# A change to a kernel

A Trainium2 kernel in Tile for eight cores. Each change is traced through the code before it is run; then its result is given, and at the end why.

## The inputs

From the reference program:

~~~python
D_MODEL = 1024
BATCH = 1
SEQ = 2048
DEPTH = 1
CHUNK = 64
N_LEFT_CHUNKS = 8
A_HEADS = 8
A_HEAD_DIM = 64
A_WIDTH = A_HEADS * A_HEAD_DIM
REL_CLIP = 128
R_HEADS = 8
R_KEY_DIM = 64
R_VAL_DIM = 128
R_QK_WIDTH = R_HEADS * R_KEY_DIM
R_V_WIDTH = R_HEADS * R_VAL_DIM
ROPE_BASE = 10000.0
NORM_EPS = 1e-6
GN_EPS = 1e-5
NEG_INF = -1e30
IN_SPLITS = (A_WIDTH, A_WIDTH, A_WIDTH, A_WIDTH, R_QK_WIDTH, R_QK_WIDTH, R_V_WIDTH, R_V_WIDTH, D_MODEL, D_MODEL)
IN_WIDTH = 4 * A_WIDTH + 2 * R_QK_WIDTH + 2 * R_V_WIDTH + 2 * D_MODEL
kernel_name = "hybrid_chunk_attn_retention_gated"
_drawn_inputs = setup_float32
def setup_float32(seed: int = 0) -> dict:
    key = jax.random.key(0)
    ks = jax.random.split(key, 10)
    x = jax.random.normal(ks[0], (BATCH, SEQ, D_MODEL), jnp.float32)
    norm_gain = 1.0 + 0.01 * jax.random.normal(ks[1], (DEPTH, D_MODEL), jnp.float32)
    w_in = jax.random.normal(ks[2], (DEPTH, D_MODEL, IN_WIDTH), jnp.float32) * D_MODEL ** -0.5
    rel_bias = 0.5 * jax.random.normal(ks[3], (DEPTH, A_HEADS, 2 * REL_CLIP + 1), jnp.float32)
    gn_gain = 1.0 + 0.01 * jax.random.normal(ks[4], (DEPTH, R_V_WIDTH), jnp.float32)
    w_out_attn = jax.random.normal(ks[5], (DEPTH, A_WIDTH, D_MODEL), jnp.float32) * A_WIDTH ** -0.5
    w_out_ret = jax.random.normal(ks[6], (DEPTH, R_V_WIDTH, D_MODEL), jnp.float32) * R_V_WIDTH ** -0.5
    w_out = jax.random.normal(ks[7], (DEPTH, D_MODEL, D_MODEL), jnp.float32) * D_MODEL ** -0.5
    final_gain = 1.0 + 0.01 * jax.random.normal(ks[8], (D_MODEL,), jnp.float32)
    return {"x": x, "norm_gain": norm_gain, "w_in": w_in, "rel_bias": rel_bias,
            "gn_gain": gn_gain, "w_out_attn": w_out_attn, "w_out_ret": w_out_ret,
            "w_out": w_out, "final_gain": final_gain}
def setup_float32(seed=0):
    import zlib
    import numpy as np
    out = dict(_drawn_inputs(seed))
    spreads = {}
    factors = {'norm_gain': 7.951, 'rel_bias': 5.108, 'gn_gain': 8.0, 'final_gain': 5.996}
    for name, (base, spread) in spreads.items():
        noise = np.random.default_rng([zlib.crc32(name.encode()), seed]).standard_normal(out[name].shape)
        drawn = base * np.exp(spread * noise) if base else spread * noise
        out[name] = __import__('jax').numpy.asarray(drawn.astype(out[name].dtype))
    for name, factor in factors.items():
        out[name] = (out[name] * factor).astype(out[name].dtype)
    return out
def setup_inputs():
    return {k: jnp.asarray(v).astype(jnp.bfloat16) for k, v in setup_float32(0).items()}
~~~

## The kernel

This version passes the check below. Parts that the changes do not touch are left out, as marked.

~~~python
from contextlib import ExitStack
import ml_dtypes
import numpy as np
import concourse.bass as bass
import concourse.tile as tile
from concourse import mybir
from concourse.libnrt import PhysicalAddress
from concourse.replica_groups import get_dma_mask_from_physical, logical_to_physical_core_id
F32 = mybir.dt.float32
BF16 = mybir.dt.bfloat16
F16 = mybir.dt.float16
I32 = mybir.dt.int32
AF = mybir.ActivationFunctionType
ALU = mybir.AluOpType
AX = mybir.AxisListType
ENG = mybir.EngineType
BIG = 60000.0
GROUPS = [list(range(8))]
def input_shard_spec():
    return {"x": (None, ("core_a", "core_b", "hbm"), None)}
def _tables():
    h = np.arange(8, dtype=np.float64)
# ... lines 23 to 37 left out
    qrows[6, 128:192] = -BIG
    qrows = qrows.reshape(7, 2, 128)[:, :, ::-1].reshape(7, 256)
    inv = np.power(10000.0, -np.arange(32, dtype=np.float64) / 32)
    ang = np.arange(2048, dtype=np.float64)[:, None] * inv[None]
    cos, sin = np.cos(ang), np.sin(ang)
    rot = np.concatenate([cos, cos, -sin, sin], axis=1)
    rot = rot.reshape(8, 2, 128, 128).transpose(0, 2, 1, 3).reshape(8, 128, 256)
    k = np.arange(128)[:, None]
    q = np.arange(128)[None, :]
    dmat = np.exp(np.abs(q - k)[:, None, :] * lg[None, :, None]) * 0.125
    dmat = dmat * ((k // 64) <= (q // 64))[:, None, :]
    j = np.arange(128)
    qd = np.zeros((128, 4, 128))
    g128 = np.zeros((128, 4))
    for pr in range(4):
        for half in range(2):
            hh = 2 * pr + half
            sl = slice(64 * half, 64 * half + 64)
            qd[sl, pr, :] = 0.125 * np.exp((j + 1.0) * lg[hh])[None]
            g128[sl, pr] = np.exp(128.0 * lg[hh])
    kd = np.exp((127.0 - j)[:, None] * lg[None, :])
    sw = np.zeros((8, 128, 7, 4))
    for r in range(8):
        for s in range(min(r, 7)):
            sw[r, :, s, :] = g128 ** (2 * (r - 1 - s))
    rep = lambda a: np.broadcast_to(a.reshape(1, 128, -1), (8, 128, a.size // 128))
    blobf = np.concatenate([rot, rep(kd), rep(g128), sw.reshape(8, 128, 28)], axis=2)
    eye = np.eye(128)
    blobh = np.concatenate([2 * eye, eye[::-1], dmat.reshape(128, 1024), qd.reshape(128, 512)], axis=1)
    krows = np.broadcast_to(krows.reshape(8, 7, 3, 1, 256), (8, 7, 3, 8, 256)).reshape(8, 7, 6144)
    qrows = np.broadcast_to(qrows.reshape(7, 1, 256), (7, 8, 256)).reshape(7, 2048)
    return dict(
        krows=krows.astype(np.float16), qrows=qrows.astype(np.float16),
        blobf=np.ascontiguousarray(blobf.astype(np.float32)),
        blobh=blobh.astype(np.float16), ident=eye.astype(np.float16),
    )
def _peer(arm, rank):
    base = arm.logical - arm.logical % 8
    node = int(arm) // 128
    phys = logical_to_physical_core_id(base + rank, node % 4, trn_type="TRN2")
    return phys
def kernel(tc: tile.TileContext, ins: dict, outs: list) -> None:
    nc = tc.nc
    T = {n: nc.inline_tensor(a, name="tab_" + n) for n, a in _tables().items()}
    x, w_in = ins["x"], ins["w_in"]
    out = outs[0]
    pid = nc.partition_id()
    def send_to(cc, arm, rank, dst, src, sem):
        phys = _peer(arm, rank)
        mask = get_dma_mask_from_physical(arm.pa.phys % 128, phys % 128)
        pa = PhysicalAddress.from_phys(phys)
        cc.remote_dma(dst, src, remote_sem=sem, pid=pa.pnc, routing_id=arm.pa.rid, dma_engine_mask=mask)
        return bin(mask).count("1")
    def send_16(cc, arm, rank, dst, src, sem):
        mask = get_dma_mask_from_physical(arm.pa.phys % 128, _peer(arm, rank) % 128)
        if bin(mask).count("1") == 16:
            return send_to(cc, arm, rank, dst, src, sem)
        n = src.shape[-1] // 2
        return send_to(cc, arm, rank, dst[:, :n], src[:, :n], sem) + send_to(cc, arm, rank, dst[:, n:], src[:, n:], sem)
    with ExitStack() as es:
        P = lambda n, b=1: es.enter_context(tc.tile_pool(name=n, bufs=b))
        const = P("const")
        wring = P("wring", 8)
        main = P("main")
        work = P("work", 2)
        one = P("one", 1)
        psA = es.enter_context(tc.psum_pool(name="psA", bufs=2))
        psT = es.enter_context(tc.psum_pool(name="psT", bufs=1))
        psS = es.enter_context(tc.psum_pool(name="psS", bufs=1))
        psP = es.enter_context(tc.psum_pool(name="psP", bufs=2))
        psO = es.enter_context(tc.psum_pool(name="psO", bufs=1))
        dram = es.enter_context(tc.tile_pool(name="dram", bufs=1, space=bass.MemoryType.DRAM))
        es.enter_context(tc.manual_schedule(engines={ENG.PE, ENG.SP}))
        pace = dram.tile([32, 2], BF16, name="pace")
        loaded = []
        def new_w(shape=(128, 8, 512), name="w"):
            if len(loaded) >= 2:
                n = len(loaded)
                nc.sync.dma_start(out=pace[n:n + 1, :], in_=loaded[n - 2])
            t = wring.tile(list(shape), BF16, name=name, tag="w")
            loaded.append(t[127:128, shape[1] - 1, shape[2] - 2:shape[2]])
            return t
        wz = work.tile([128, 512], F16, name="wz", tag="pP")
        nc.vector.memset(wz[:], 0.0)
        wps = psA.tile([128, 512], F32, name="wps", tag="mm")
        for _ in range(14):
            nc.tensor.matmul(wps[:], lhsT=wz[:, 0:128], rhs=wz[:], start=True, stop=True)
        def load_w(src, kt):
            t = new_w()
            nc.sync.dma_start(out=t[:, :kt, :], in_=src)
            return t
        def win(c0):
            return w_in[0, :, c0:c0 + 512].rearrange("(kt p) c -> p kt c", p=128)
        def load_win(c0):
            return load_w(win(c0), 8)
        xt = main.tile([128, 2, 1024], BF16, name="xt")
        ident = const.tile([128, 128], F16, name="ident")
        gain8 = const.tile([16, 128], BF16, name="gain8")
        rel = const.tile([8, 257], BF16, name="rel")
        blobf = const.tile([128, 296], F32, name="blobf")
        blobh = const.tile([128, 1792], F16, name="blobh")
        Kaug = main.tile([128, 7182], F16, name="Kaug", tag="kaug")[0:71, 0:6144].rearrange("p (s h k) -> p s h k", s=3, h=8)
        Qaug = main.tile([71, 8, 256], F16, name="Qaug")
        nc.sync.dma_start(out=xt[:, 0, :], in_=x[0, 0:128, :])
        nc.sync.dma_start(out=ident[:], in_=T["ident"][:, :])
        nc.sync.dma_start(out=xt[:, 1, :], in_=x[0, 128:256, :])
        nc.sync.dma_start(out=gain8[0:8, :], in_=ins["norm_gain"][0, :].rearrange("(kt p) -> kt p", p=128))
        nc.sync.dma_start(out=gain8[8:16, :], in_=ins["gn_gain"][0, :].rearrange("(kt p) -> kt p", p=128))
        wv = new_w()
        for hf in range(2):
            nc.sync.dma_start(out=wv[:, 4 * hf:4 * hf + 4, :], in_=win(1024)[:, 4 * hf:4 * hf + 4, :])
        nc.sync.dma_start(out=rel[:], in_=ins["rel_bias"][0, :, :])
        gain32 = const.tile([128, 16], F32, name="gain32")
        E = const.tile([8, 384], BF16, name="E")
        nc.gpsimd.tensor_copy(E[:, 0:128], rel[:, 256:257].to_broadcast([8, 128]))
        nc.gpsimd.tensor_copy(E[:, 128:384], rel[:, 256:0:-1])
        Eh = const.tile([8, 128], F16, name="Eh")
        nc.gpsimd.tensor_copy(Eh[:], E[:, 0:128])
        pg = psP.tile([128, 16], F32, name="pgain", tag="st")
        nc.tensor.matmul(pg[:], lhsT=gain8[:], rhs=ident[0:16, 0:16], start=True, stop=True)
        nc.scalar.activation(gain32[:], pg[:], AF.Copy)
        wk = load_win(512)
        Ed = dram.tile([8, 384], BF16, name="Ed")
        nc.sync.dma_start(out=Ed[:], in_=E[:])
        Ehd = dram.tile([8, 128], F16, name="Ehd")
        nc.sync.dma_start(out=Ehd[:], in_=Eh[:])
        nc.sync.dma_start(out=Qaug[64:71, :, :].rearrange("p h q -> p (h q)"), in_=T["qrows"][:, :])
        nc.sync.dma_start(out=Kaug[64:71, :, :, :].rearrange("p s h k -> p (s h k)"), in_=T["krows"][bass.ds(pid, 1), :, :].rearrange("o p k -> p (o k)"))
        for b in range(2):
            nc.gpsimd.dma_start(out=Qaug[65 + b:66 + b, :, b * 128:(b + 1) * 128], in_=Ehd[:].unsqueeze(0))
        nc.sync.dma_start(out=blobf[:], in_=T["blobf"][bass.ds(pid, 1), :, :].rearrange("o p c -> p (o c)"))
        wkr = load_win(2560)
        NB = const.tile([128, 8, 640], BF16, name="NB")
        nc.gpsimd.memset(NB[:, :, 0:384], 0.0)
        src = Ed[:, :]
        nc.sync.dma_start(out=NB[:, :, 384:640], in_=bass.AP(src.tensor, src.offset + 1, [[1, 128], [384, 8], [1, 256]]))
        wvr = [load_win(3072 + 512 * c) for c in range(2)]
        wq = load_win(0)
        wqr = load_win(2048)
        nc.sync.dma_start(out=blobh[:], in_=T["blobh"][:, :])
        rot = blobf[:, 0:256].rearrange("p (b c) -> p b c", b=2)
        kd = blobf[:, 256:264]
        g128 = blobf[:, 264:268]
        sw = blobf[:, 268:296].rearrange("p (s a) -> p s a", s=7)
        qd = blobh[:, 1280:1792].rearrange("p (a q) -> p a q", a=4)
        ident2 = blobh[:, 0:128]
        flip = blobh[:, 128:256]
        dmat = blobh[:, 256:1280].rearrange("p (h q) -> p h q", h=8)
        def rsqrt(dst, v, n):
            y = work.tile([128, 8], F32, name="rs_y")[:, :n]
            t = work.tile([128, 8], F32, name="rs_t")[:, :n]
            nc.vector.tensor_scalar(y.bitcast(I32), v.bitcast(I32), -0.5, float(0x5F3759DF), ALU.mult, ALU.add)
            for it in range(2):
                o = dst if it == 1 else y
                nc.vector.tensor_tensor(t, y, y, ALU.mult)
                nc.vector.scalar_tensor_tensor(t, t, -0.5, v, ALU.mult, ALU.mult)
                nc.vector.scalar_tensor_tensor(o, t, 1.5, y, ALU.add, ALU.mult)
        hTs = [main.tile([128, 4, 256], F16, name="hT%d" % i) for i in range(2)]
        def hT(kt, lo=0, hi=256):
            return hTs[kt // 4][:, kt % 4, lo:hi]
        rstd = const.tile([128, 2], F32, name="rstd")
        def norm(b):
            ss = work.tile([128, 2], F32, name="ss")
            junk = work.tile([128, 2, 512], BF16, name="junk", tag="pP")
            ms = work.tile([128, 1], F32, name="ms")
            if b == 0:
                nc.scalar.activation(junk[:, 0, :], xt[:, b, 0:512], AF.Square, accum_out=ss[:, 0:1])
                nc.vector.scalar_tensor_tensor(junk[:, 1, :], xt[:, b, 512:1024], 1.0, xt[:, b, 512:1024], ALU.mult, ALU.mult, accum_out=ss[:, 1:2])
                nc.vector.tensor_scalar(ms[:], ss[:, 1:2], 1.0 / 1024, 1e-6, ALU.mult, ALU.add)
                nc.vector.scalar_tensor_tensor(ms[:], ss[:, 0:1], 1.0 / 1024, ms[:], ALU.mult, ALU.add)
            else:
                nc.scalar.activation(junk[:], xt[:, b, :], AF.Square, accum_out=ss[:, 0:1])
                nc.vector.tensor_scalar(ms[:], ss[:, 0:1], 1.0 / 1024, 1e-6, ALU.mult, ALU.add)
            rsqrt(rstd[:, b:b + 1], ms[:], 1)
            dg = const.tile([128, 128], F16, name="dg%d" % b)
            nc.vector.tensor_scalar(dg[:], ident[:], rstd[:, b:b + 1], None, ALU.mult)
            return dg
        def norm_T(b, dg):
            bs = slice(b * 128, (b + 1) * 128)
            for half in range(2):
                pool, tag = ((psT, "tr"), (psO, "o"))[half] if b == 0 else (psP, "st")
                pt = pool.tile([128, 4, 128], F32, name="pt", tag=tag)
# ... lines 220 to 230 left out
        Vwin = main.tile([128, 3, 2, 8, 64], F16, name="Vwin")
        def proj_tok(w, b, between=None):
            ps = psA.tile([128, 512], F32, name="psp", tag="mm")
            for kt in range(8):
                nc.tensor.matmul(ps[:], lhsT=hT(kt, b * 128, (b + 1) * 128), rhs=w[:, kt, :], start=(kt == 0), stop=(kt == 7))
                if kt == 5 and between:
                    between()
            return ps
        def proj_feat(w, m2):
            ps = psA.tile([128, 2, 256], F32, name="psf", tag="mm")
            for i in range(2):
                m = 2 * m2 + i
                for kt in range(8):
                    nc.tensor.matmul(ps[:, i, :], lhsT=w[:, kt, m * 128:(m + 1) * 128], rhs=hT(kt), start=(kt == 0), stop=(kt == 7))
            return ps
# ... lines 246 to 250 left out
        for m2 in range(2):
# ... lines 252 to 255 left out
        with tc.collective(replica_groups=GROUPS, shared_outs=[Kaug[0:64, 0:2, :, :], Vwin[:, 0:2, :, :, :]], sems=1, alternate_barrier_sems=True) as cc:
            (rv,) = cc.sems
            for arm in tc.SwitchCoreId([ENG.Pool], n=256):
                r = arm.logical % 8
                inc = 0
                for t, flat in ((Vwin[:], "p b h d -> p (b h d)"), (Kaug[0:64, :, :, :], "p h k -> p (h k)")):
                    for d in (1, 2):
                        dst, src = t[:, 2 - d].rearrange(flat), t[:, 2].rearrange(flat)
                        inc += send_16(cc, arm, (r + d) % 8, dst, src, rv)
            cc.wait_inc(rv, inc, acquire=[Kaug[0:64, 0:2, :, :], Vwin[:, 0:2, :, :, :]])
        qk_tok = main.tile([128, 2, 2, 512], F16, name="qk_tok")
        def rope(ps, b, which):
            v = ps[:].rearrange("p (h d) -> p h d", h=8)
            t1 = work.tile([128, 8, 64], F32, name="t1", tag="t1")
            nc.vector.tensor_tensor(t1[:], v, rot[:, b, 0:64].unsqueeze(1).to_broadcast([128, 8, 64]), ALU.mult)
            t2 = work.tile([128, 8, 64], F32, name="t2", tag="t2")
            for hf in range(2):
                nc.vector.tensor_tensor(
                    t2[:, :, 32 * hf:32 * hf + 32], v[:, :, 32 - 32 * hf:64 - 32 * hf],
                    rot[:, b, 64 + 32 * hf:96 + 32 * hf].unsqueeze(1).to_broadcast([128, 8, 32]), ALU.mult)
            nc.gpsimd.tensor_tensor(
                qk_tok[:, b, which, :].rearrange("p (h d) -> p h d", h=8), t1[:], t2[:], ALU.add)
        for b in range(2):
            rope(proj_tok(wkr, b), b, 1)
        kw = main.tile([128, 2, 512], F16, name="kw")
# ... lines 281 to 285 left out
        vr = main.tile([128, 2, 1024], F16, name="vr")
# ... lines 287 to 290 left out
        KV0 = main.tile([128, 4, 128], F32, name="KV0")
        Csend = main.tile([128, 4, 128], BF16, name="Csend")
        gK = main.tile([128, 4, 128], F32, name="gK", tag="gk")
        def q_feat(m2):
            ps = proj_feat(wq, m2)
            for half in range(2):
                sl = slice(64 * half, 64 * half + 64)
                nc.scalar.activation(
                    Qaug[0:64, 4 * m2 + half:4 * m2 + 4:2, :].rearrange("p h (b q) -> p h b q", b=2),
                    ps[sl, :, :].rearrange("p h (b q) -> p h b q", b=2)[:, :, :, ::-1], AF.Copy, scale=0.125)
        q_feat(0)
        for b in range(2):
            for p2 in range(2):
                pool, tag = (psP, "st") if b == 0 else ((psT, "tr"), (psO, "o"))[p2]
                ps = pool.tile([128, 2, 256], F32, name="pskv", tag=tag)
# ... lines 306 to 318 left out
        Call_t = main.tile([128, 8, 512], BF16, name="Call", tag="ct")
        Call = Call_t[:]
        with tc.collective(replica_groups=GROUPS, shared_outs=[Call], sems=1) as cc:
            (rv,) = cc.sems
            inc = cc.remote_dma_broadcast_einops(Call, Csend[:].rearrange("p a e -> p (a e)"), remote_sem=rv, repeat="R p f -> S p R f")
            cc.wait_inc(rv, inc, acquire=[Call])
        q_feat(1)
        for b in range(2):
            rope(proj_tok(wqr, b), b, 0)
        gaT = main.tile([128, 4, 256], F16, name="gaT")
        gr = main.tile([128, 2, 1024], F16, name="gr")
        thms = {}
        def gate(ps, dst):
            th = work.tile([128, 512], F32, name="th", tag="th")
            nc.scalar.activation(th[:], ps, AF.Tanh, scale=0.5)
            nc.vector.scalar_tensor_tensor(dst, th[:], 1.0, ps, ALU.add, ALU.mult)
        def fillers():
            def steps(w, b, ps):
                for kt in range(8):
                    nc.tensor.matmul(ps[:], lhsT=hT(kt, b * 128, (b + 1) * 128), rhs=w[:, kt, :], start=(kt == 0), stop=(kt == 7))
                    yield
            def feat(w, m2, ps):
                for i in range(2):
                    m = 2 * m2 + i
                    for kt in range(8):
                        nc.tensor.matmul(ps[:, i, :], lhsT=w[:, kt, m * 128:(m + 1) * 128], rhs=hT(kt), start=(kt == 0), stop=(kt == 7))
                        if kt % 2:
                            yield
            w = load_win(1536)
            for m2 in range(2):
                ps = psA.tile([128, 2, 256], F32, name="psf", tag="mm")
                yield from feat(w, m2, ps)
                gate(ps[:].rearrange("p m q -> p (m q)"), gaT[:, 2 * m2:2 * m2 + 2, :].rearrange("p m q -> p (m q)"))
            for c in range(2):
                w = load_win(4096 + 512 * c)
                for b in range(2):
                    ps = psA.tile([128, 512], F32, name="psp", tag="mm")
                    yield from steps(w, b, ps)
                    gate(ps[:], gr[:, b, c * 512:(c + 1) * 512])
            thm = thms[0] = main.tile([128, 2, 8, 256], BF16, name="thm", tag="ct")
            for c, which in ((0, 0), (0, 1), (1, 0), (1, 1)):
                w = load_win(5120 + 1024 * which + 512 * c)
                for m2 in range(2):
                    ps = psA.tile([128, 2, 256], F32, name="psf", tag="mm")
# ... lines 363 to 365 left out
        def fill(n):
            for _ in range(n):
                if next(fgen, "end") == "end":
                    return False
            return True
        go = [main.tile([128, 1536], F16, name="go%d" % b) for b in range(2)]
        recs, pPs, pTs = {}, {}, {}
        def at_S(b, h):
            sp = psS.tile([128, 1024], F32, name="sp", tag="s")
# ... lines 375 to 383 left out
            nm = work.tile([128, 1], F32, name="nm")
            ns = work.tile([128, 640], F32, name="ns")
            nc.vector.tensor_tensor_reduce(ns[:], sp[:, 0:640], NB[:, h, :], -1.0, 3.0e38, ALU.add, ALU.min, nm[:])
            sm = work.tile([128, 1], F32, name="sme")
            pP = pPs[b, h] = work.tile([128, 640], F16, name="pP", tag="pP")
            nc.scalar.activation(pP[:], ns[:], AF.Exp, scale=-1.0, bias=nm[:], accum_out=sm[:])
            rec = recs[b, h] = work.tile([128, 1], F32, name="rec", bufs=4)
            nc.vector.reciprocal(rec[:], sm[:])
        def at_T(b, h):
            tp = psP.tile([128, 5, 128], F16, name="tp", tag="st")
            for kb in range(5):
                nc.tensor.transpose(tp[:, kb, :], pPs[b, h][:, kb * 128:(kb + 1) * 128], ident[:])
            pT = pTs[b, h] = work.tile([128, 5, 128], F16, name="pT", tag="pT")
            if h % 2:
                nc.vector.tensor_copy(pT[:], tp[:])
            else:
                nc.scalar.activation(pT[:], tp[:], AF.Copy)
        def at_O(b, h):
            op = psO.tile([128, 64], F32, name="op", tag="o")
            for kb in range(5):
                nc.tensor.matmul(op[:], lhsT=pTs[b, h][:, kb, :], rhs=Vwin[:, (b + kb) // 2, (b + kb) % 2, h, :], start=(kb == 0), stop=(kb == 4))
            hs = slice(64 * h, 64 * h + 64)
            nc.vector.tensor_scalar(go[b][:, hs], op[:], recs[b, h][:], None, ALU.mult)
        St = main.tile([128, 2, 4, 2, 128], BF16, name="St")
        qbd = main.tile([128, 2, 4, 2, 128], F16, name="qbd")
        nc.gpsimd.memset(St[:], 0.0)
        nc.gpsimd.memset(qbd[:], 0.0)
        acc = main.tile([128, 4, 128], F32, name="acc", tag="gk")
        for s in range(7):
            dst = acc if s == 0 else work.tile([128, 4, 128], F32, name="sacc", tag="t1")
# ... lines 414 to 416 left out
        for half in range(2):
            sl = slice(64 * half, 64 * half + 64)
            nc.gpsimd.tensor_copy(St[sl, 0, :, half, :], acc[sl, :, :])
            t = work.tile([128, 4, 128], F32, name="st1", tag="t1")
            nc.gpsimd.tensor_tensor(t[sl, :, :], acc[sl, :, :], g128[sl, :].unsqueeze(2).to_broadcast([64, 4, 128]), ALU.mult)
            nc.gpsimd.tensor_tensor(St[sl, 1, :, half, :], t[sl, :, :], KV0[sl, :, :], ALU.add)
        def retention(b):
            tq = psT.tile([128, 8, 128], F16, name="tq", tag="tr")
            for w in range(2):
                for pr in range(4):
                    nc.tensor.transpose(tq[:, 4 * w + pr, :], qk_tok[:, b, w, pr * 128:(pr + 1) * 128], ident[:])
            kT = one.tile([128, 4, 128], F16, name="kT")
            nc.scalar.activation(kT[:], tq[:, 4:8, :], AF.Copy)
            for half in range(2):
                sl = slice(64 * half, 64 * half + 64)
                nc.scalar.activation(qbd[sl, b, :, half, :], tq[sl, 0:4, :], AF.Copy)
            qwT = one.tile([128, 4, 128], F16, name="qwT")
            nc.vector.tensor_tensor(qwT[:], tq[:, 0:4, :], qd, ALU.mult)
            yield
            prs = []
            for hg in range(2):
                sp = psP.tile([128, 4, 128], F32, name="rs", tag="st")
                for i in range(2):
                    pr = 2 * hg + i
                    nc.tensor.matmul(sp[:, 2 * i:2 * i + 2, :], lhsT=kT[:, pr, :], rhs=qbd[:, b, pr, :, :], start=True, stop=True)
                pr_ = work.tile([128, 4, 128], F16, name="pr_")
                nc.vector.tensor_tensor(pr_[:], sp[:], dmat[:, 4 * hg:4 * hg + 4, :], ALU.mult)
                prs.append(pr_)
                yield
            for hg in range(2):
                op = psT.tile([128, 4, 128], F32, name="ro", tag="tr")
                for i in range(2):
                    pr = 2 * hg + i
                    nc.tensor.matmul(op[:, 2 * i:2 * i + 2, :], lhsT=qwT[:, pr, :], rhs=St[:, b, pr, :, :], start=(i == 0), stop=False, skip_group_check=True)
                for i in range(4):
                    h = 4 * hg + i
                    nc.tensor.matmul(op[:, i, :], lhsT=prs[hg][:, i, :], rhs=vr[:, b, h * 128:(h + 1) * 128], start=False, stop=True, skip_group_check=True)
                oc = work.tile([128, 4, 128], F32, name="oc", tag="t2")
                nc.scalar.activation(oc[:], op[:], AF.Copy)
                st6 = work.tile([128, 4, 6], F32, name="st6")
                mv = work.tile([128, 4, 2], F32, name="mv")
                for i in range(4):
                    nc.vector.bn_stats(st6[:, i, :], oc[:, i, :])
                for i in range(4):
                    nc.vector.bn_aggr(mv[:, i, :], st6[:, i, :])
                vv = work.tile([128, 4], F32, name="vv")
                nc.vector.tensor_scalar(vv[:], mv[:, :, 1], 4.0, 4e-5, ALU.mult, ALU.add)
                rs = work.tile([128, 4], F32, name="rsd")
                rsqrt(rs[:], vv[:], 4)
                nb = work.tile([128, 4], F32, name="nb")
                nc.vector.scalar_tensor_tensor(nb[:], mv[:, :, 0], -1.0, rs[:], ALU.mult, ALU.mult)
                orn = work.tile([128, 4, 128], F16, name="orn")
                for i in range(4):
                    nc.gpsimd.tensor_scalar(orn[:, i, :], oc[:, i, :], rs[:, i:i + 1], nb[:, i:i + 1], ALU.mult, ALU.add)
                nc.gpsimd.tensor_tensor(
                    go[b][:, 512 + 512 * hg:1024 + 512 * hg], orn[:].rearrange("p h e -> p (h e)"),
                    gr[:, b, 512 * hg:512 * hg + 512], ALU.mult)
                yield
        goT = [one.tile([128, 12, 128], F16, name="goT%d" % b) for b in range(2)]
        mT = [None, None]
        outw = {}
        def load_out():
            nc.sync.dma_start(out=fg[:], in_=ins["final_gain"][:].partition_broadcast(128))
            woa_t = new_w((128, 4, 1024), "woa")
            nc.sync.dma_start(out=woa_t[:], in_=ins["w_out_attn"][0, :, :].rearrange("(kt p) c -> p kt c", p=128))
            outw["a"] = [woa_t[:, :, c * 512:(c + 1) * 512] for c in range(2)]
            outw["r"] = [load_w(ins["w_out_ret"][0, :, c * 512:(c + 1) * 512].rearrange("(kt p) c -> p kt c", p=128), 8) for c in range(2)]
            outw["o"] = [load_w(ins["w_out"][0, :, c * 512:(c + 1) * 512].rearrange("(kt p) c -> p kt c", p=128), 8) for c in range(2)]
        fg = const.tile([128, 1024], BF16, name="fg")
        outr = out[0, :, :].rearrange("(r b p) d -> b p r d", r=8, b=2)
        def go_T(b, part):
            pool, tag = ((psO, "o"), (psT, "tr"), (psP, "st"))[part]
            pt = pool.tile([128, 4, 128], F16 if part else F32, name="pg", tag=tag)
            for i in range(4):
                gs = go[b][:, (4 * part + i) * 128:(4 * part + i + 1) * 128]
                if part == 0:
                    nc.tensor.matmul(pt[:, i, :], lhsT=gs, rhs=flip, start=True, stop=True)
                else:
                    nc.tensor.transpose(pt[:, i, :], gs, ident[:])
            if part == 0:
                nc.vector.tensor_tensor(goT[b][:, 0:4, :], pt[:], gaT[:, :, 128 * b:128 * b + 128], ALU.mult)
            elif part == 1:
                nc.vector.tensor_tensor(goT[b][:, 4:8, :], pt[:], gain32[:, 8:12].unsqueeze(2).to_broadcast([128, 4, 128]), ALU.mult)
            else:
                for i in range(4):
                    nc.scalar.activation(goT[b][:, 8 + i, :], pt[:, i, :], AF.Copy, scale=gain32[:, 12 + i:13 + i])
        def branch(b, c):
            if c == 0:
                mT[b] = one.tile([128, 8, 128], F16, name="mT%d" % b)
            pa = psA.tile([128, 4, 128], F32, name="pa", tag="mm")
            pr = psA.tile([128, 4, 128], F32, name="prr", tag="mm")
            for ps, lo, n, w in ((pa, 0, 4, outw["a"][c]), (pr, 4, 8, outw["r"][c])):
                for f in range(4):
                    for kt in range(n):
                        nc.tensor.matmul(ps[:, f, :], lhsT=w[:, kt, f * 128:(f + 1) * 128], rhs=goT[b][:, lo + kt, :], start=(kt == 0), stop=(kt == n - 1))
            th = thms[0][:, :, 4 * c:4 * c + 4, b * 128:(b + 1) * 128]
            ta = one.tile([128, 4, 128], F16, name="ta")
            nc.vector.scalar_tensor_tensor(ta[:], th[:, 0], 1.0, pa[:], ALU.add, ALU.mult)
            tr = one.tile([128, 4, 128], F16, name="trr")
            nc.vector.scalar_tensor_tensor(tr[:], th[:, 1], 1.0, pr[:], ALU.add, ALU.mult)
            nc.vector.tensor_tensor(mT[b][:, 4 * c:4 * c + 4, :], ta[:], tr[:], ALU.add)
        yfs, s2s, pys = {}, {}, {}
        s4 = const.tile([128, 4], F32, name="s4")
        sv = const.tile([128, 1], F32, name="sv")
        rfh = const.tile([128, 1], F32, name="rfh")
        y0 = const.tile([128, 512], BF16, name="y0")
        yA = const.tile([128, 256], F32, name="yA")
        m2i = const.tile([128, 257], I32, name="m2")
        m2 = m2i[:, 0:256].bitcast(BF16)
        rf1 = m2i[:, 256:257].bitcast(F32)
        def wout0(c, half):
            if half == 0:
                pys[c] = psA.tile([128, 512], F32, name="py", tag="mm")
            py = pys[c]
            for kt in range(4 * half, 4 * half + 4):
                nc.tensor.matmul(py[:], lhsT=mT[0][:, kt, :], rhs=outw["o"][c][:, kt, :], start=(kt == 0), stop=(kt == 7))
            if half == 0:
                return
            if c == 0:
                s2s[0] = work.tile([128, 2], F32, name="s2")
                yfs[0] = [work.tile([128, 512], F32, name="yf", tag=t) for t in ("t1", "t2")]
            cs = slice(c * 512, (c + 1) * 512)
            jk = work.tile([128, 512], BF16, name="jk", tag="pT")
            y = work.tile([128, 512], F32, name="y", tag="th")
            nc.vector.scalar_tensor_tensor(y[:], py[:], 0.5, xt[:, 0, cs], ALU.mult, ALU.add)
            nc.scalar.activation(jk[:], y[:], AF.Square, accum_out=s2s[0][:, c:c + 1])
            nc.gpsimd.tensor_tensor(yfs[0][c][:], y[:], fg[:, cs], ALU.mult)
            sm = s2s[0][:, 0:1]
            if c == 0:
                nc.vector.tensor_scalar(sm, sm, 1.0 / 1024, 1e-6, ALU.mult, ALU.add)
            else:
                nc.vector.scalar_tensor_tensor(sm, s2s[0][:, 1:2], 1.0 / 1024, sm, ALU.mult, ALU.add)
                rf = work.tile([128, 1], F32, name="rf")
                rsqrt(rf[:], sm, 1)
                orow = one.tile([128, 1024], BF16, name="orow")
                nc.scalar.activation(orow[:, 0:512], yfs[0][0][:], AF.Copy, scale=rf[:])
                nc.vector.tensor_scalar(orow[:, 512:1024], yfs[0][1][:], rf[:], None, ALU.mult)
                return orow
        q4 = lambda g: slice(g * 256, (g + 1) * 256)
        def wout1(g, half):
            c = g // 2
            if half == 0:
                pool, tag = ((psA, "mm"), (psP, "st"))[g % 2]
                pys[2 + g] = pool.tile([128, 256], F32, name="py", tag=tag)
                nc.tensor.matmul(pys[2 + g][:], lhsT=ident2, rhs=xt[:, 1, q4(g)], start=True, stop=False)
            py = pys[2 + g]
            for kt in range(4 * half, 4 * half + 4):
                nc.tensor.matmul(py[:], lhsT=mT[1][:, kt, :], rhs=outw["o"][c][:, kt, 256 * (g % 2):256 * (g % 2) + 256], start=False, stop=(kt == 7))
            if half == 0:
                return
            jk = work.tile([128, 256], BF16, name="jk", tag="pT")
            square = lambda: nc.scalar.activation(jk[:], py[:], AF.Square, scale=0.5, accum_out=s4[:, g:g + 1])
            if g < 2:
                nc.vector.scalar_tensor_tensor(y0[:, q4(g)], py[:], 0.5, fg[:, q4(g)], ALU.mult, ALU.mult)
                square()
            else:
                square()
            if g == 2:
                nc.vector.scalar_tensor_tensor(yA[:], py[:], 0.5, fg[:, q4(g)], ALU.mult, ALU.mult)
            if g == 0:
                nc.vector.tensor_scalar(sv[:], s4[:, 0:1], 1.0 / 1024, 1e-6, ALU.mult, ALU.add)
            else:
                nc.vector.scalar_tensor_tensor(sv[:], s4[:, g:g + 1], 1.0 / 1024, sv[:], ALU.mult, ALU.add)
            if g == 3:
                rsqrt(rf1, sv[:], 1)
                nc.vector.tensor_scalar(rfh[:], rf1, 0.5, None, ALU.mult)
                nc.scalar.activation(m2[:, 0:256], yA[:], AF.Copy, scale=rf1)
                nc.vector.scalar_tensor_tensor(m2[:, 256:512], py[:], rfh[:], fg[:, q4(g)], ALU.mult, ALU.mult)
        RANKS = (1, 2, 4, 3, 5, 6, 7)
        def inc_of(arm, q):
            return bin(get_dma_mask_from_physical(_peer(arm, q) % 128, arm.pa.phys % 128)).count("1")
        def gather0(cc, sems, orow, og):
            for arm in tc.SwitchCoreId([ENG.Pool, ENG.SP], n=256):
                r = arm.logical % 8
                if r == 0:
                    cc.wait_entry_barrier(synchronizes=shared)
                    nc.sync.dma_start(out=outr[0][:, 0, :], in_=orow[:])
                    for q in RANKS:
                        cc.wait_inc(sems[q - 1], inc_of(arm, q), acquire=[og[q // 4][:, q % 4, :]])
                        nc.sync.dma_start(out=outr[0][:, q, :], in_=og[q // 4][:, q % 4, :])
                else:
                    send_to(cc, arm, 0, og[r // 4][:, r % 4, :], orow[:], sems[r - 1])
        def send1(cc, sems, c):
            for arm in tc.SwitchCoreId([ENG.Pool], n=256):
                r = arm.logical % 8
                if r:
                    dst = og1[:, r - 1, 0:256] if c == 0 else og1[:, r - 1, 256:513]
                    send_to(cc, arm, 0, dst, y0[:].bitcast(I32) if c == 0 else m2i[:], sems[r - 1])
        def gather1(cc, sems):
            for arm in tc.SwitchCoreId([ENG.Pool, ENG.SP, ENG.DVE], n=256):
                r = arm.logical % 8
                if r == 0:
                    nc.vector.tensor_scalar(y0[:], y0[:], rf1, None, ALU.mult)
                    nc.sync.dma_start(out=outr[1][:, 0, 0:512], in_=y0[:])
                    nc.sync.dma_start(out=outr[1][:, 0, 512:1024], in_=m2[:, 0:512])
                    for q in RANKS:
                        row = og1[:, q - 1, :]
                        cc.wait_inc(sems[q - 1], 2 * inc_of(arm, q), acquire=[row])
                        ahead = row[:, 0:256].bitcast(BF16)
                        nc.vector.tensor_scalar(ahead, ahead, row[:, 512:513].bitcast(F32), None, ALU.mult)
                        nc.sync.dma_start(out=outr[1][:, q, :], in_=row[:, 0:512].bitcast(BF16))
        ret = [retention(0), retention(1)]
        heads = [(b, h) for b in range(2) for h in range(8)]
        pieces = {t: 0 for t in (4, 5, 6, 8, 9)} | {t: 1 for t in (10, 11, 12, 13, 14)}
        for t in range(16):
            at_S(*heads[t])
            fill(3)
            if t >= 1:
                at_T(*heads[t - 1])
            fill(5 if t == 0 else 2)
            if t in pieces:
                next(ret[pieces[t]], None)
            if t >= 2:
                at_O(*heads[t - 2])
# ... lines 631 to 634 left out
            if t == 13:
                go_T(0, 2)
        next(ret[1], None)
        load_out()
        og0 = [wring.tile([128, 4, 1024], BF16, name="og", tag="w") for c in range(2)]
        og1 = main.tile([128, 7, 513], I32, name="og1", tag="kaug")
        while fill(4):
            pass
        shared = [t[:] for t in og0] + [og1[:]]
        with tc.collective(replica_groups=GROUPS, shared_outs=shared, sems=14, alternate_barrier_sems=True) as cc:
            branch(0, 0)
            at_T(*heads[15])
            at_O(*heads[14])
            branch(0, 1)
            at_O(*heads[15])
            go_T(1, 1)
# ... lines 651 to 655 left out
            o0 = wout0(1, 1)
            gather0(cc, cc.sems[0:7], o0, og0)
            branch(1, 0)
            branch(1, 1)
            for g in range(4):
                wout1(g, 0)
            for g in range(4):
                wout1(g, 1)
                if g % 2:
                    send1(cc, cc.sems[7:14], g // 2)
            gather1(cc, cc.sems[7:14])
~~~

## The check

Each version is built for the chip and then run in the instruction-level simulator with its race detector on. The run must end, and the outputs must be finite and agree with the reference within bounds. A version can fail by a data race, a semaphore race, a deadlock, NaN or inf, wrong values, a read of memory that it has not written, or a refusal by the build. The simulator fills memory that was never written with NaN and refuses most reads of bytes that still belong to an earlier tile. Tile gives a tile its slot at its first write; tiles of one tag take their slots in the order in which the code first writes them, while other ready work may be reordered; a deadlock over slots is found when the kernel is built.

## Change 1, to the kernel above

~~~diff
--- before.py
+++ after.py
@@ -61,7 +61,8 @@
         for s in range(min(r, 7)):
             sw[r, :, s, :] = g128 ** (2 * (r - 1 - s))
     rep = lambda a: np.broadcast_to(a.reshape(1, 128, -1), (8, 128, a.size // 128))
-    blobf = np.concatenate([rot, rep(kd), rep(g128), sw.reshape(8, 128, 28)], axis=2)
+    pair = (k % 64 == q % 64) / 1024.0
+    blobf = np.concatenate([rot, rep(kd), rep(g128), sw.reshape(8, 128, 28), rep(pair)], axis=2)
     eye = np.eye(128)
     blobh = np.concatenate([2 * eye, eye[::-1], dmat.reshape(128, 1024), qd.reshape(128, 512)], axis=1)
     krows = np.broadcast_to(krows.reshape(8, 7, 3, 1, 256), (8, 7, 3, 8, 256)).reshape(8, 7, 6144)
@@ -134,7 +135,7 @@
         ident = const.tile([128, 128], F16, name="ident")
         gain8 = const.tile([16, 128], BF16, name="gain8")
         rel = const.tile([8, 257], BF16, name="rel")
-        blobf = const.tile([128, 296], F32, name="blobf")
+        blobf = const.tile([128, 424], F32, name="blobf")
         blobh = const.tile([128, 1792], F16, name="blobh")
         Kaug = main.tile([128, 7182], F16, name="Kaug", tag="kaug")[0:71, 0:6144].rearrange("p (s h k) -> p s h k", s=3, h=8)
         Qaug = main.tile([71, 8, 256], F16, name="Qaug")
@@ -157,6 +158,9 @@
         nc.tensor.matmul(pg[:], lhsT=gain8[:], rhs=ident[0:16, 0:16], start=True, stop=True)
         nc.scalar.activation(gain32[:], pg[:], AF.Copy)
         wk = load_win(512)
+        wkr = load_win(2560)
+        nc.sync.dma_start(out=blobf[:], in_=T["blobf"][bass.ds(pid, 1), :, :].rearrange("o p c -> p (o c)"))
+        wvr = [load_win(3072 + 512 * c) for c in range(2)]
         Ed = dram.tile([8, 384], BF16, name="Ed")
         nc.sync.dma_start(out=Ed[:], in_=E[:])
         Ehd = dram.tile([8, 128], F16, name="Ehd")
@@ -165,19 +169,17 @@
         nc.sync.dma_start(out=Kaug[64:71, :, :, :].rearrange("p s h k -> p (s h k)"), in_=T["krows"][bass.ds(pid, 1), :, :].rearrange("o p k -> p (o k)"))
         for b in range(2):
             nc.gpsimd.dma_start(out=Qaug[65 + b:66 + b, :, b * 128:(b + 1) * 128], in_=Ehd[:].unsqueeze(0))
-        nc.sync.dma_start(out=blobf[:], in_=T["blobf"][bass.ds(pid, 1), :, :].rearrange("o p c -> p (o c)"))
-        wkr = load_win(2560)
         NB = const.tile([128, 8, 640], BF16, name="NB")
         nc.gpsimd.memset(NB[:, :, 0:384], 0.0)
         src = Ed[:, :]
         nc.sync.dma_start(out=NB[:, :, 384:640], in_=bass.AP(src.tensor, src.offset + 1, [[1, 128], [384, 8], [1, 256]]))
-        wvr = [load_win(3072 + 512 * c) for c in range(2)]
         wq = load_win(0)
         wqr = load_win(2048)
         nc.sync.dma_start(out=blobh[:], in_=T["blobh"][:, :])
         rot = blobf[:, 0:256].rearrange("p (b c) -> p b c", b=2)
         kd = blobf[:, 256:264]
         g128 = blobf[:, 264:268]
+        pair = blobf[:, 296:424]
         sw = blobf[:, 268:296].rearrange("p (s a) -> p s a", s=7)
         qd = blobh[:, 1280:1792].rearrange("p (a q) -> p a q", a=4)
         ident2 = blobh[:, 0:128]
@@ -477,12 +479,16 @@
         outw = {}
         def load_out():
             nc.sync.dma_start(out=fg[:], in_=ins["final_gain"][:].partition_broadcast(128))
+            for c in range(2):
+                nc.sync.dma_start(out=fg2[64 * c:64 * c + 64, :], in_=ins["final_gain"][512 * c:512 * c + 512].partition_broadcast(64))
+            nc.gpsimd.tensor_scalar(fg2[:], fg2[:], 0.5, None, ALU.mult)
             woa_t = new_w((128, 4, 1024), "woa")
             nc.sync.dma_start(out=woa_t[:], in_=ins["w_out_attn"][0, :, :].rearrange("(kt p) c -> p kt c", p=128))
             outw["a"] = [woa_t[:, :, c * 512:(c + 1) * 512] for c in range(2)]
             outw["r"] = [load_w(ins["w_out_ret"][0, :, c * 512:(c + 1) * 512].rearrange("(kt p) c -> p kt c", p=128), 8) for c in range(2)]
             outw["o"] = [load_w(ins["w_out"][0, :, c * 512:(c + 1) * 512].rearrange("(kt p) c -> p kt c", p=128), 8) for c in range(2)]
         fg = const.tile([128, 1024], BF16, name="fg")
+        fg2 = const.tile([128, 512], BF16, name="fg2")
         outr = out[0, :, :].rearrange("(r b p) d -> b p r d", r=8, b=2)
         def go_T(b, part):
             pool, tag = ((psO, "o"), (psT, "tr"), (psP, "st"))[part]
@@ -500,12 +506,14 @@
             else:
                 for i in range(4):
                     nc.scalar.activation(goT[b][:, 8 + i, :], pt[:, i, :], AF.Copy, scale=gain32[:, 12 + i:13 + i])
-        def branch(b, c):
+        def branch(b, c, between=None):
             if c == 0:
                 mT[b] = one.tile([128, 8, 128], F16, name="mT%d" % b)
             pa = psA.tile([128, 4, 128], F32, name="pa", tag="mm")
             pr = psA.tile([128, 4, 128], F32, name="prr", tag="mm")
             for ps, lo, n, w in ((pa, 0, 4, outw["a"][c]), (pr, 4, 8, outw["r"][c])):
+                if between and ps is pr:
+                    between()
                 for f in range(4):
                     for kt in range(n):
                         nc.tensor.matmul(ps[:, f, :], lhsT=w[:, kt, f * 128:(f + 1) * 128], rhs=goT[b][:, lo + kt, :], start=(kt == 0), stop=(kt == n - 1))
@@ -516,14 +524,6 @@
             nc.vector.scalar_tensor_tensor(tr[:], th[:, 1], 1.0, pr[:], ALU.add, ALU.mult)
             nc.vector.tensor_tensor(mT[b][:, 4 * c:4 * c + 4, :], ta[:], tr[:], ALU.add)
         yfs, s2s, pys = {}, {}, {}
-        s4 = const.tile([128, 4], F32, name="s4")
-        sv = const.tile([128, 1], F32, name="sv")
-        rfh = const.tile([128, 1], F32, name="rfh")
-        y0 = const.tile([128, 512], BF16, name="y0")
-        yA = const.tile([128, 256], F32, name="yA")
-        m2i = const.tile([128, 257], I32, name="m2")
-        m2 = m2i[:, 0:256].bitcast(BF16)
-        rf1 = m2i[:, 256:257].bitcast(F32)
         def wout0(c, half):
             if half == 0:
                 pys[c] = psA.tile([128, 512], F32, name="py", tag="mm")
@@ -552,36 +552,43 @@
                 nc.scalar.activation(orow[:, 0:512], yfs[0][0][:], AF.Copy, scale=rf[:])
                 nc.vector.tensor_scalar(orow[:, 512:1024], yfs[0][1][:], rf[:], None, ALU.mult)
                 return orow
-        q4 = lambda g: slice(g * 256, (g + 1) * 256)
-        def wout1(g, half):
-            c = g // 2
-            if half == 0:
-                pool, tag = ((psA, "mm"), (psP, "st"))[g % 2]
-                pys[2 + g] = pool.tile([128, 256], F32, name="py", tag=tag)
-                nc.tensor.matmul(pys[2 + g][:], lhsT=ident2, rhs=xt[:, 1, q4(g)], start=True, stop=False)
-            py = pys[2 + g]
-            for kt in range(4 * half, 4 * half + 4):
-                nc.tensor.matmul(py[:], lhsT=mT[1][:, kt, :], rhs=outw["o"][c][:, kt, 256 * (g % 2):256 * (g % 2) + 256], start=False, stop=(kt == 7))
-            if half == 0:
-                return
+        s4 = const.tile([128, 4], F32, name="s4")
+        epsc = const.tile([128, 1], F32, name="epsc")
+        nc.gpsimd.memset(epsc[:], 512e-6)
+        rf1 = const.tile([128, 2], F32, name="rf1")
+        yA = const.tile([128, 2, 256], F32, name="yA")
+        m2 = [const.tile([128, 512], BF16, name="m2_%d" % hf) for hf in range(2)]
+        vps = []
+        def sides(out, lhsT, rhs, start, stop):
+            for c in range(2):
+                nc.tensor.matmul(out[64 * c:64 * c + 64, :], lhsT=lhsT(c), rhs=rhs(c), start=start, stop=stop)
+        def mean_sq(hf, rhs, start, stop):
+            sides(vps[hf], lambda c: pair[:, 64 * c:64 * c + 64], lambda c: rhs, start, stop)
+        def wout1_x():
+            vt = psS.tile([128, 1024], F32, name="vps", tag="s")
+            for hf in range(2):
+                vps.append(vt[:, 512 * hf:512 * hf + 1])
+                for a in range(2):
+                    pool, tag = (psP, "st") if hf == 0 else ((psT, "tr"), (psO, "o"))[a]
+                    py = pys[hf, a] = pool.tile([128, 256], F32, name="py", tag=tag)
+                    sides(py, lambda c: ident2[:, 64 * hf:64 * hf + 64], lambda c: xt[:, 1, 512 * c + 256 * a:512 * c + 256 * a + 256], True, False)
+                mean_sq(hf, epsc[:], True, False)
+        def wout1(hf, a):
+            py = pys[hf, a]
+            for kt in range(8):
+                sides(py, lambda c: mT[1][:, kt, 64 * hf:64 * hf + 64], lambda c: outw["o"][c][:, kt, 256 * a:256 * a + 256], False, kt == 7)
             jk = work.tile([128, 256], BF16, name="jk", tag="pT")
-            square = lambda: nc.scalar.activation(jk[:], py[:], AF.Square, scale=0.5, accum_out=s4[:, g:g + 1])
-            if g < 2:
-                nc.vector.scalar_tensor_tensor(y0[:, q4(g)], py[:], 0.5, fg[:, q4(g)], ALU.mult, ALU.mult)
-                square()
-            else:
-                square()
-            if g == 2:
-                nc.vector.scalar_tensor_tensor(yA[:], py[:], 0.5, fg[:, q4(g)], ALU.mult, ALU.mult)
-            if g == 0:
-                nc.vector.tensor_scalar(sv[:], s4[:, 0:1], 1.0 / 1024, 1e-6, ALU.mult, ALU.add)
-            else:
-                nc.vector.scalar_tensor_tensor(sv[:], s4[:, g:g + 1], 1.0 / 1024, sv[:], ALU.mult, ALU.add)
-            if g == 3:
-                rsqrt(rf1, sv[:], 1)
-                nc.vector.tensor_scalar(rfh[:], rf1, 0.5, None, ALU.mult)
-                nc.scalar.activation(m2[:, 0:256], yA[:], AF.Copy, scale=rf1)
-                nc.vector.scalar_tensor_tensor(m2[:, 256:512], py[:], rfh[:], fg[:, q4(g)], ALU.mult, ALU.mult)
+            s = s4[:, 2 * hf + a:2 * hf + a + 1]
+            if a == 0:
+                nc.vector.tensor_tensor(yA[:, hf, :], py[:], fg2[:, 0:256], ALU.mult)
+            nc.scalar.activation(jk[:], py[:], AF.Square, scale=0.5, accum_out=s)
+        def norm1(hf):
+            mean_sq(hf, s4[:, 2 * hf:2 * hf + 1], False, False)
+            mean_sq(hf, s4[:, 2 * hf + 1:2 * hf + 2], False, True)
+            rf = rf1[:, hf:hf + 1]
+            rsqrt(rf, vps[hf], 1)
+            nc.scalar.activation(m2[hf][:, 0:256], yA[:, hf, :], AF.Copy, scale=rf)
+            nc.vector.scalar_tensor_tensor(m2[hf][:, 256:512], pys[hf, 1][:], rf, fg2[:, 256:512], ALU.mult, ALU.mult)
         RANKS = (1, 2, 4, 3, 5, 6, 7)
         def inc_of(arm, q):
             return bin(get_dma_mask_from_physical(_peer(arm, q) % 128, arm.pa.phys % 128)).count("1")
@@ -596,25 +603,22 @@
                         nc.sync.dma_start(out=outr[0][:, q, :], in_=og[q // 4][:, q % 4, :])
                 else:
                     send_to(cc, arm, 0, og[r // 4][:, r % 4, :], orow[:], sems[r - 1])
-        def send1(cc, sems, c):
+        def send1(cc, sems, hf):
             for arm in tc.SwitchCoreId([ENG.Pool], n=256):
                 r = arm.logical % 8
                 if r:
-                    dst = og1[:, r - 1, 0:256] if c == 0 else og1[:, r - 1, 256:513]
-                    send_to(cc, arm, 0, dst, y0[:].bitcast(I32) if c == 0 else m2i[:], sems[r - 1])
-        def gather1(cc, sems):
-            for arm in tc.SwitchCoreId([ENG.Pool, ENG.SP, ENG.DVE], n=256):
+                    send_to(cc, arm, 0, og1[:, r - 1, hf, :], m2[hf][:], sems[r - 1])
+        def gather1(cc, sems, hf):
+            for arm in tc.SwitchCoreId([ENG.Pool, ENG.SP], n=256):
                 r = arm.logical % 8
                 if r == 0:
-                    nc.vector.tensor_scalar(y0[:], y0[:], rf1, None, ALU.mult)
-                    nc.sync.dma_start(out=outr[1][:, 0, 0:512], in_=y0[:])
-                    nc.sync.dma_start(out=outr[1][:, 0, 512:1024], in_=m2[:, 0:512])
+                    store = lambda q, t: nc.sync.dma_start(
+                        out=out[0, 256 * q + 128 + 64 * hf:256 * q + 192 + 64 * hf, :].rearrange("t (c d) -> c t d", c=2), in_=t)
+                    store(0, m2[hf][:])
                     for q in RANKS:
-                        row = og1[:, q - 1, :]
-                        cc.wait_inc(sems[q - 1], 2 * inc_of(arm, q), acquire=[row])
-                        ahead = row[:, 0:256].bitcast(BF16)
-                        nc.vector.tensor_scalar(ahead, ahead, row[:, 512:513].bitcast(F32), None, ALU.mult)
-                        nc.sync.dma_start(out=outr[1][:, q, :], in_=row[:, 0:512].bitcast(BF16))
+                        t = og1[:, q - 1, hf, :]
+                        cc.wait_inc(sems[q - 1], inc_of(arm, q), acquire=[t])
+                        store(q, t)
         ret = [retention(0), retention(1)]
         heads = [(b, h) for b in range(2) for h in range(8)]
         pieces = {t: 0 for t in (4, 5, 6, 8, 9)} | {t: 1 for t in (10, 11, 12, 13, 14)}
@@ -637,11 +641,11 @@
         next(ret[1], None)
         load_out()
         og0 = [wring.tile([128, 4, 1024], BF16, name="og", tag="w") for c in range(2)]
-        og1 = main.tile([128, 7, 513], I32, name="og1", tag="kaug")
+        og1 = main.tile([128, 7, 2, 512], BF16, name="og1", tag="kaug")
         while fill(4):
             pass
         shared = [t[:] for t in og0] + [og1[:]]
-        with tc.collective(replica_groups=GROUPS, shared_outs=shared, sems=14, alternate_barrier_sems=True) as cc:
+        with tc.collective(replica_groups=GROUPS, shared_outs=shared, sems=21, alternate_barrier_sems=True) as cc:
             branch(0, 0)
             at_T(*heads[15])
             at_O(*heads[14])
@@ -656,11 +660,14 @@
             o0 = wout0(1, 1)
             gather0(cc, cc.sems[0:7], o0, og0)
             branch(1, 0)
-            branch(1, 1)
-            for g in range(4):
-                wout1(g, 0)
-            for g in range(4):
-                wout1(g, 1)
-                if g % 2:
-                    send1(cc, cc.sems[7:14], g // 2)
-            gather1(cc, cc.sems[7:14])
+            branch(1, 1, wout1_x)
+            wout1(0, 0)
+            wout1(0, 1)
+            wout1(1, 0)
+            norm1(0)
+            send1(cc, cc.sems[7:14], 0)
+            wout1(1, 1)
+            norm1(1)
+            send1(cc, cc.sems[14:21], 1)
+            gather1(cc, cc.sems[7:14], 0)
+            gather1(cc, cc.sems[14:21], 1)
~~~

### Trace

1. Hunks in order.
 - `_tables`: adds `pair` (128x128), appended to `blobf`, whose tile grows from 296 to 424 columns.
 - Loads: `wkr`, `blobf` and `wvr` move ahead of `Ed`/`Ehd`/`Qaug`/`Kaug` on SP. The view `pair = blobf[:, 296:424]` is added.
 - `load_out`: adds `fg2` [128,512], two DMAs, and a halving on GpSimd.
 - `branch`: gains a `between` callback.
 - Old `s4`, `sv`, `rfh`, `y0`, `yA`, `m2i` go. New `s4`, `epsc`, `rf1`, `yA` [128,2,256] F32 and two `m2_%d` [128,512] BF16 come.
 - `wout1` is rebuilt as `wout1_x`, `wout1(hf, a)` and `norm1`, using tags "s", "st", "tr", "o".
 - `send1`/`gather1`: one semaphore per rank and half; `og1` becomes [128,7,2,512] BF16; `sems` goes from 14 to 21. The tail is reordered.

2. Table. `k` and `q` are set before `dmat`, ahead of the new line. `rep(pair)` gives 128 columns: 256+8+4+28 = 296, and 296+128 = 424, which equals the tile. The view 296:424 is exact.

3. Moved loads. Does the order of tag "w" change? Before: wv, wk, wkr, wvr0, wvr1, wq, wqr. After: the same seven. Pace reads: `wkr` (n=2) reads loaded[0] = wv, wvr0 reads wk, wvr1 reads wkr. All are loads issued earlier on SP, and the seven fit eight slots, so no cycle arises. `Ed` still follows the GpSimd copies into `E`, and the `NB` load still follows `Ed`. The last pace row is 18 of 32 (7+7+5 = 19 loads).

4. `fg2`. Rows 64c..64c+63 receive `final_gain[512c:512c+512]`, so all 128 rows are written before the in-place halving, which Tile orders by the tile's accesses. It is defined before `load_out()` is called. GpSimd touches SBUF only.

5. PSUM space. `vt` is [128,1024] F32, two banks, the shape that `sp` had on tag "s". hf=0 uses the two "st" banks, hf=1 uses "tr" and "o". The pools sum to 2+1+2+2+1 = 8 banks. Could the first writes at `between` wait for ever? That point is between `pa` and `pr` of `branch(1, 1)`. The users of "s", "st", "tr", "o" printed before it (among them at_S, at_T, at_O, retention, go_T) have readers that do not depend on later PE work. `pa`/`prr` keep the two "mm" slots and are read by DVE. No cycle shows; lines 651-655 are left out.

6. Accumulation bits. `sides` writes partitions 0-63, then 64-127. Does the second start=True erase the first? The Trainium skill's PSUM page says that `first_mm` clears the bank over the quadrants written; these are quadrants 0-1 and 2-3, hence disjoint. `py` opens with `ident2`, then kt 0..7, closing at kt=7. `vps[0]` and `vps[1]` are at columns 0 and 512, different banks. Each opens with `epsc` and then adds twice.

7. Values. `epsc` gives 2 * 512e-6/1024 = 1e-6. `s4[:, 2*hf+a]` holds the sum of (py/2)^2 over 256 columns; `pair` sums partitions t and 64+t, and a = 0, 1 covers the rest: 1024 columns over 1024. `py` = 2x + mT·w, and `fg2` carries the 0.5. With a = 0 it goes to `m2[:, 0:256]`, with a = 1 to 256:512, while partition 64c+t is output columns 512c on. `store` maps "c t d" with rows 256q+128+64hf; for q=7, hf=1 the end row is 1792+128+128 = 2048. The numbers agree. The store pairs a [2,64,512] destination with a [128,512] source; the counts are equal, but whether the builder wants equal shapes the Trainium skill does not say.

8. Operand legality. `rsqrt(rf, vps[hf], 1)`: VectorE reads PSUM F32 once per instruction; `t` and `y` are SBUF. The multiply for `yA` and the last one for `m2` have one PSUM input each. `pair`, `epsc` and `s4` are all F32 operands of the matmul. No illegal operand shows.

9. Semaphores. Previously the wait was `2 * inc_of` for two sends on one semaphore; now each half has its own and waits for one `inc_of`. The removed DVE rescale of received rows is gone because `rf` is applied before sending. `og1` per half is 1024 bytes, matching `m2[hf]`; its 7*2*512*2 = 14336 bytes fit the Kaug slot of 14364. The entry barrier wait of rank 0 remains in `gather0`, ahead of `gather1` on SP.

10. SBUF space. Growth is not large, but is the total near the limit? Bytes per partition, padded to 32, for what is printed:
 - `wring`: 8 * 8192 = 65536.
 - `main`: xt 4096, kaug 14368, Qaug 4096, hT 4096, Vwin 6144, qk_tok 4096, kw 2048, vr 4096, KV0 2048, Csend 1024, gk 2048, ct 8192, gaT 2048, gr 4096, go 6144, St 4096, qbd 4096 = 76832.
 - `const`: ident 256, gain8 256, rel 544, blobf 1696, blobh 3584, gain32 64, E 768, Eh 256, NB 10240, rstd 32, dg0/dg1 512, fg 2048, fg2 1024, s4/epsc/rf1 96, yA 2048, m2 2048 = 25472.
 - `work`, two buffers: pP 4096 (junk is 2048), t1 4096, t2 4096, th 4096, ns 5120, pT 2560, pr_ 2048, orn 2048 = 28160. Twelve small tags at 64 = 768, rec 128, st6 192. Sum 29248.
 - `one`: kT 1024, qwT 1024, goT 6144, mT 4096, ta 1024, trr 1024, orow 2048 = 16384.
 Total: 65536+76832+25472+29248+16384 = 213472.

11. The limit. The Trainium skill's SBUF page gives 224 KiB active less 16 KiB of DMA-descriptor scratch, about 208 KiB: 229376-16384 = 212992. The total exceeds it by 480 bytes, and left-out lines can only add tiles. Did the earlier version fit? Additions: blobf 512, fg2 1024, s4/epsc/rf1 96, yA 2048, m2 2048 = 5728. Removals: y0 1024, yA 1024, m2i 1056, s4/sv/rfh 96 = 3200. Net +2528, so the earlier printed total was 210944, which leaves 2048 free. That agrees with a passing build.

12. Could any of these share bytes? All pools enter one `ExitStack` and stay open to the end; every tag counted is distinct and written. `const`, `main` and `one` have one slot per tag, and pairs such as `hT%d`, `go%d` are live together. Without the 32-byte padding about 654 bytes would be saved and the total would fit, so the result rests on the padding, which the allocator does apply.

13. Weighing. Arithmetic, banks, semaphores and order all close on the printed lines. The one fault found is certain on every schedule if the limit is 212992: `yA` doubling, two `m2` tiles, `fg2` and the wider `blobf` push the pools past the partition's space. The build is expected to refuse the kernel for lack of SBUF; the store's unequal shapes are a lesser risk of the same kind.

Verdict before the run: the build refuses it (chance of passing: 24 in 100).

### Result

The version was refused by the build.

~~~text
ValueError: Not enough space for pool "one" with 16 kb per partition, max_allocated=0 in MemoryType.SB. There was 15.375 kb per partition left
Pool allocated at kernel.py:114
~~~

## Trying a fix

Steps 10 to 13 found it. Pool "one" needs 16 kb per partition and 15.375 kb is left: 640 bytes short, against 480 counted. Moving `yA` from `const` (2048 bytes) into two 1024-byte tiles on `work`'s existing two-slot tag "th" adds no slot.

~~~diff
--- before.py
+++ after.py
@@ -557,5 +557,5 @@
         nc.gpsimd.memset(epsc[:], 512e-6)
         rf1 = const.tile([128, 2], F32, name="rf1")
-        yA = const.tile([128, 2, 256], F32, name="yA")
+        yAs = {}
         m2 = [const.tile([128, 512], BF16, name="m2_%d" % hf) for hf in range(2)]
         vps = []
@@ -581,5 +581,6 @@
             s = s4[:, 2 * hf + a:2 * hf + a + 1]
             if a == 0:
-                nc.vector.tensor_tensor(yA[:, hf, :], py[:], fg2[:, 0:256], ALU.mult)
+                yAs[hf] = work.tile([128, 256], F32, name="yA", tag="th")
+                nc.vector.tensor_tensor(yAs[hf][:], py[:], fg2[:, 0:256], ALU.mult)
             nc.scalar.activation(jk[:], py[:], AF.Square, scale=0.5, accum_out=s)
         def norm1(hf):
@@ -588,5 +589,5 @@
             rf = rf1[:, hf:hf + 1]
             rsqrt(rf, vps[hf], 1)
-            nc.scalar.activation(m2[hf][:, 0:256], yA[:, hf, :], AF.Copy, scale=rf)
+            nc.scalar.activation(m2[hf][:, 0:256], yAs[hf][:], AF.Copy, scale=rf)
             nc.vector.scalar_tensor_tensor(m2[hf][:, 256:512], pys[hf, 1][:], rf, fg2[:, 256:512], ALU.mult, ALU.mult)
         RANKS = (1, 2, 4, 3, 5, 6, 7)
~~~

`const` shrinks by 2048 bytes, so 17.375 kb should remain for the 16 kb pool. The two `yA` tiles follow the `y` tiles of `wout0` on "th"; those are read by the `Square` and the product with `fg`, neither waiting for `wout1`, so no slot cycle arises. Faults hidden by the refusal remain possible: the store pairs [2,64,512] with [128,512], and the 21 semaphores are untried. Chance of passing: 72 in 100.

The patched version passed the check.

The run confirms that freeing 2048 bytes in `const` lets pool "one" fit, and that the check accepts the "th" slots, the store shapes and the 21 semaphores; the patched version was not run on a chip. The patch cures the fault and keeps the whole change. What it gives up is separate bytes: each `yA` write now waits for the readers of the earlier tile in its "th" slot.

## Why change 1 failed

The deciding rule is that all the SBUF pools, open at once, must fit together in the usable space of a partition. It comes from the message, and the roughly 208 KiB of the Trainium skill's SBUF page agrees with it. Before the change the pools were 2528 bytes smaller, which left 1888 bytes spare. With `yA` in slots that already exist, 1408 bytes remain.

On a chip. The build refuses this version, so no program exists and nothing reaches a chip.

The trace in hindsight. Steps 10 to 12 decided it by adding the pools up in bytes; the 16384 for `one` and the net "+2528" recount correctly. Step 11's "exceeds it by 480 bytes" is counted from 212992 as if exact, where the page's figure is about 208 KiB. The shortfall is 160 bytes more than that; its "leaves 2048 free" is too high by the same 160.

The patched version keeps the lines that steps 5, 7 and 13 doubted and passes: the store's [2,64,512] against [128,512] shapes are accepted, and the PSUM slots do not deadlock despite the left-out lines. Step 13's second risk is therefore no fault.

To carry over. When a change adds persistent `const` tiles to a kernel that nearly fills SBUF, add every pool's tags times buffers in padded bytes and subtract the removed tiles. A short-lived tile can go into a slot of a tag that is already at least as large, provided that no slot cycle arises.
